# A change to a kernel

A Trainium2 kernel in raw Bass. Each change is traced through the code before it is run; then its result is given, and at the end why.

## The inputs

From the reference program:

~~~python
D_MODEL = 1024
BATCH = 1
SEQ = 256
DEPTH = 2
CHUNK = 64
N_A = DEPTH // 2
N_B = DEPTH - N_A
HGRN_EXPAND = 128
HGRN_HEADS = D_MODEL // 128
HGRN_FDIM = HGRN_HEADS * HGRN_EXPAND
HGRN_VDIM = D_MODEL // HGRN_HEADS
DIFF_HEADS = D_MODEL // 128
DIFF_HEAD_DIM = D_MODEL // DIFF_HEADS // 2
Q_BLOCK = 128
REL_BUCKETS = 32
REL_MAX_DIST = 128
D_FF = 4 * D_MODEL
EPS = 1e-6
NEG_INF = -1e30
DEPTH_2 = 1
PLE_DIM = 256
MIX_WIDTH = D_MODEL
ATTN_WIDTH = MIX_WIDTH // 2
CONV_WIDTH = MIX_WIDTH - ATTN_WIDTH
V_DIM = 64
NOPE_DIM = 64
ROPE_DIM = 32
N_ATTN_HEADS = ATTN_WIDTH // V_DIM
Q_RANK = D_MODEL // 4
KV_RANK = D_MODEL // 4
N_CONV_GROUPS = 8
CONV_K = 3
IN_COLS = Q_RANK + KV_RANK + ROPE_DIM + 3 * CONV_WIDTH
D_FF_2 = ((8 * D_MODEL // 3 + 255) // 256) * 256
ROPE_THETA = 10000.0
_drawn_inputs = setup_inputs
def setup_inputs(seed=0):
    out = dict(first_inputs(seed))
    for name, value in second_inputs(seed + 1).items():
        if name != "x":
            out[name + "_2"] = value
    return out
def setup_inputs(seed=0):
    import zlib
    import numpy as np
    out = dict(_drawn_inputs(seed))
    spreads = {}
    factors = {'b_norm_pre': 3.206,
     'q_norm_2': 8.0,
     'kv_norm_2': 3.491,
     'attn_group_norm_2': 3.529,
     'conv_group_norm_2': 3.605,
     'ffn_post_norm_2': 3.006,
     'ple_norm_2': 4.9}
    for name, (base, spread) in spreads.items():
        noise = np.random.default_rng([zlib.crc32(name.encode()), seed]).standard_normal(out[name].shape)
        drawn = base * np.exp(spread * noise) if base else spread * noise
        out[name] = __import__('jax').numpy.asarray(drawn.astype(out[name].dtype))
    for name, factor in factors.items():
        out[name] = (out[name] * factor).astype(out[name].dtype)
    return out
~~~

## The kernel

This version passes the check below. Parts that the changes do not touch are left out, as marked.

~~~python
import math
from contextlib import ExitStack
import numpy as np
import concourse.bass as bass
from concourse import mybir
F32 = mybir.dt.float32
F32R = mybir.dt.float32r
I32 = mybir.dt.int32
U32 = mybir.dt.uint32
ALU = mybir.AluOpType
ACT = mybir.ActivationFunctionType
AX = mybir.AxisListType
P = 128
D = 1024
S = 256
KT = D // P
FF = 4 * D
FF2 = 2816
HEADS = 8
CHUNK = 64
AH = 8
NOPE, ROPE, VD = 64, 32, 64
QD = NOPE + ROPE
RANK = D // 4
CONV = 512
EPS = 1e-6
# ... lines 27 to 76 left out
N_VEC = 118
# ... lines 78 to 80 left out
V_A_PRE = N_VEC + N_VEC2
N_DMA_VEC = len(VEC_ROWS) + 2
STREAM = [("q", 1, 4), ("f", 1, 4), ("i", 1, 4), ("g", 1, 4), ("a_out", 1, 4), ("up0", 1, 16), ("down0", 4, 4),
          ("k", 1, 4), ("v", 1, 4), ("bq", 1, 4), ("b_out", 1, 4), ("up1", 1, 16), ("down1", 4, 4),
# ... lines 85 to 100 stand in the diff
NORM, SQ0 = {}, {}
_s = 0
for _n, (_name, _pairs) in enumerate(NORM_LIST):
# ... lines 104 to 109 stand in the diff
XS0, XN0 = {}, {}
_s = _n = 0
for _name, _pairs in XS_LIST:
    XS0[_name], XN0[_name] = _s, _n
    _s += _pairs
    if _name in ("hgrn", "attn", "cq", "ckv", "p", "att", "conv"):
        _n += _pairs
N_LEVELS = 1 + len(LEVELS)
def layered_kernel(nc, a, out):
    ctx = ExitStack()
    with ctx:
# ... lines 121 to 133 left out
        xs = sb("xs", [P, KT, 2 * S], F32R)
        mo = sb("mo", [P, KT, S])
        sq = sb("sq", [P, KT, S])
        tmp = sb("tmp", [P, 2, 2, S])
        ms = sb("ms", [P, S])
        guess = sb("guess", [P, S])
        step = sb("step", [P, S])
        rstd = sb("rstd", [P, S])
        rstd2 = sb("rstd2", [P, S])
        fold = sb("fold", [P, S])
# ... lines 144 to 150 left out
        small = sb("small", [P, 64])
# ... lines 152 to 188 left out
        zc = over("zc", [P, 4, S], F32, 0)
# ... lines 190 to 204 left out
        ple = over("ple", [P, KT, S], F32, 10 * K8)
        rowbuf = over("rowbuf", [P, 2, D], F32, 0)
        ps = ctx.enter_context(nc.psum_tensor("ps", [P, 8, 512], F32))
        NS, B5, B6, B7 = 4, 5, 6, 7
        rel_dram = nc.dram_tensor("rel_rows", [16, REL], F32, kind="Internal").ap()
        def sem(name):
            return ctx.enter_context(nc.semaphore(name))
# ... lines 212 to 214 left out
        w_used = sem("w_used")
        small_ready = sem("small_ready")
        pair_copied = sem("pair_copied")
# ... lines 218 to 225 stand in the diff
        h_ready = sem("h_ready")
        h_first = sem("h_first")
# ... lines 228 to 231 left out
        dve_chain = sem("dve_chain")
# ... lines 233 to 237 left out
        rstd_ready = sem("rstd_ready")
        spread = sem("spread")
# ... lines 240 to 261 left out
        folded = sem("folded")
# ... lines 263 to 265 left out
        zc_ready = sem("zc_ready")
# ... lines 267 to 276 left out
        pg_sum, pg_sig, pg_mul = sem("pg_sum"), sem("pg_sig"), sem("pg_mul")
        row_turned, out_done = sem("row_turned"), sem("out_done")
# ... lines 279 to 284 stand in the diff
                e.wait_ge(h_head, r + 1)
            else:
                e.wait_ge(h_ready, 3 * r + j)
        def wait(e, s, v):
            if not isinstance(v, int) or v > 0:
                e.wait_ge(s, v)
        def times(e, n, body, peel=0):
# ... lines 292 to 301 left out
        def _(sp):
# ... lines 303 to 320 left out
            def square(name, w, n_units, col0=0, peel=0):
                def body(i):
                    for j in range(2):
                        for part in range(2):
                            load(name, (2, i), j, part, rows(w, 4 * P * part, 4, 256 * (2 * i + j) + col0, 256))
                times(sp, n_units // 2, body, peel)
# ... lines 327 to 370 left out
            def down2(i):
                for half in range(2):
                    for j in range(3):
                        for part in range(2):
                            nk = min(4, FF2 // P - 8 * j - 4 * part)
# ... lines 376 to 385 left out
        def _(pe):
            mm = nc.tensor.matmul
            def quantum(s, kt0, nk, last_kt, x, kind, pset, kk0=0):
                hi, lo = w_hi[:, s, :].rearrange("p (k n) -> p k n", k=4), w_lo[:, s, :].rearrange("p (k n) -> p k n", k=4)
                for kk in range(kk0, kk0 + nk):
                    kt = kt0 + kk
# ... lines 392 to 398 stand in the diff
                                o = mm(ps[:, bank, 0:S], lo[:, kk, w], x[:, kt, 0:S], start=False, stop=last)
                            else:
                                mm(ps[:, bank, 0:S], lo[:, kk, w], x[:, kt, 0:S], start=False, stop=False)
                                o = mm(ps[:, bank, :], hi[:, kk, w], x[:, kt, :], start=False, stop=last)
                        else:
                            xh = x[:, kt, n * P:(n + 1) * P]
                            xl = x[:, kt, S + n * P:S + (n + 1) * P]
                            mm(ps[:, bank, 0:S], xh, hi[:, kk, :], start=first, stop=False)
                            mm(ps[:, bank, 0:S], xh, lo[:, kk, :], start=False, stop=False)
                            o = mm(ps[:, bank, 0:S], xl, hi[:, kk, :], start=False, stop=last)
                return o
            def first_two(name, x, waits, mid=None):
                u, p = UNIT0[name], PAIR0[name]
                pe.wait_ge(pair_summed, p)
                for b, k2 in ((0, 0), (1, 0), (0, 1), (1, 1), (0, 2), (0, 3), (1, 2), (1, 3)):
# ... lines 414 to 422 left out
                    if b == 0 and k2 % 2:
                        o.then_inc(w_used, 1)
                    elif (b, k2) == (1, 3):
                        o.then_inc(w_used, 2)
# ... lines 427 to 432 stand in the diff
                def body(i):
# ... lines 434 to 436 left out
                    for b in range(body_pairs):
                        pr = i * body_pairs + b + p0
                        pset = (p0 + b) % 2
                        wait(pe, pair_summed, pr - 1)
                        for j in range(per):
                            du = b * per + j
                            for part in range(2):
                                u = u0 + du + i * (body_pairs * per)
                                s = slot_of(u0, du, part)
                                wait(pe, lo_ready, 2 * u + part + 1)
                                kt0 = 8 * j + 4 * part
# ... lines 448 to 454 stand in the diff
            def xs_wait(name):
                def w(kt0, nk):
                    pe.wait_ge(xs_ready, XS0[name] + (kt0 + nk) // 2)
                return w
            def sum_pair(name, j):
                s0, pairs = SQ0[name], SQ_PAIRS[name]
# ... lines 461 to 463 left out
                else:
                    pe.wait_ge(sq_ready, s0 + j + 1)
# ... lines 466 to 489 left out
            def setup_rest():
# ... lines 491 to 498 left out
                mm(ps[0:16, B6, :], relb[:, :], table[0:32, T_BUCKET:T_BUCKET + REL], start=True, stop=True)\
                    .then_inc(rel_mul, 1)
            pe.wait_ge(pre_ready, 1)
            stream("q", xs, pairs=8, waits=xs_wait("x"), mid=setup_rest, two=True)
            def turn_rstd(told):
                pe.wait_ge(rstd_ready, told)
                for m in range(2):
                    o = nc.tensor.transpose(ps[:, B7, m * P:(m + 1) * P], rstd[:, m * P:(m + 1) * P], ident)
                o.then_inc(rcol_turned, 1)
            turn_rstd(1)
            def level(n):
                k_side = hk if n == 0 else None
                if n > 0:
                    pe.wait_ge(lvl_mul, n)
# ... lines 513 to 516 left out
                for half in range(2):
                    for quad in range(2):
                        c = 4 * n + 2 * half + quad
                        wait(pe, lvl_taken, c - 3)
# ... lines 521 to 541 left out
            def one_pair(name, j, kind, x, waits=None):
                u, p = UNIT0[name] + j, PAIR0[name] + j
                wait(pe, pair_summed, p - 1)
                for part in range(2):
                    pe.wait_ge(lo_ready, 2 * u + part + 1)
                    if waits is not None:
                        waits(4 * part, 4)
                    quantum((2 * u + part) % SLOTS, 4 * part, 4, KT - 1, x, kind, p % 2).then_inc(w_used, 1)
            for j in range(4):
                one_pair("i", j, "tok", xs)
            for j in range(8):
                level(j)
                if j % 2 == 0:
                    one_pair("g", j // 2, "feat", xs)
            outer_level()
            pe.wait_ge(lvl_taken, 4 * N_LEVELS + 2)
            pe.wait_ge(pair_summed, PAIR0["i"] + 4)
            def spread_heads(name):
                pe.wait_ge(rstd_ready, 2 if name == "gate" else 4)
                for j in range(4):
                    for t in range(2):
                        o = mm(ps[:, j, t * S:(t + 1) * S], row_pick[:, 2 * j + t, :], rstd2[:, :],
                               start=True, stop=True)
                    o.then_inc(spread, 1)
            for j in range(4):
                wait(pe, o_copied, j - 1)
                for t in range(2):
# ... lines 569 to 571 left out
                    bank = B5 + j % 2
# ... lines 573 to 577 left out
            pe.wait_ge(pair_summed, PAIR0["g"] + 4)
# ... lines 579 to 581 left out
            stream("a_out", xs, waits=xs_wait("hgrn"), two=True)
            sums("a_post")
            stream("up0", xs, pairs=16, waits=xs_wait("m0"), mid=lambda: sums("m0_pre"), two=True)
            def us_wait(first):
                def w(kt0, nk):
                    pe.wait_ge(us_ready, first + (kt0 + nk) // 2)
                return w
            stream("down0", us, per=4, waits=us_wait(0), last_kt=FF // P - 1)
            sums("m0_post")
            stream("k", xs, waits=xs_wait("kv"), mid=lambda: sums("kv_b"), two=True)
            turn_rstd(3)
            stream("v", xs, kinds=("tok",))
            stream("bq", xs_b, waits=xs_wait("b"))
            pe.wait_ge(aq_ready, 4)
            pe.wait_ge(hankel_in, 16)
            pe.wait_ge(hankel_done, 2)
            def scores(c):
                hd, qt = c // 2, c % 2
                wait(pe, prob_ready, c - 3)
# ... lines 601 to 691 left out
            tiles = [("feat", [(2 * j * P, (2 * j + 1) * P), ((2 * j + 1) * P, (2 * j + 2) * P)]) for j in range(4)]
# ... lines 693 to 726 left out
            short("ple", xs_s, 4, tiles, "p")
# ... lines 728 to 744 left out
        def _(act):
            fn = nc.scalar.activation
            chain = [0]
            def link(ins):
                chain[0] += 1
                ins.then_inc(act_chain, 1)
                act.wait_ge(act_chain, chain[0])
            act.dma_start(table[:, 0:T_LEVEL], a["tables"][:, 0:T_LEVEL]).then_inc(tab_in, 16)
            def hi(unit, reg=0, stepu=0, part=0):
                if isinstance(reg, int):
                    unit, reg, stepu = unit + reg * stepu, 0, 0
                if unit >= N_UNITS:
                    return
                g0 = 2 * unit + part
                s = g0 % SLOTS
                act.wait_ge(raw_in[s], 16 * (g0 // SLOTS + 1) + reg * (8 * stepu))
                wait(act, w_used, g0 + 1 - SLOTS + reg * (2 * stepu))
                raw, dst = w_raw[:, s, :], w_hi[:, s, :]
                if unit == UNIT0["in2"] + 2 and stepu == 0:
                    r = raw[:, 0:4 * ROPE].rearrange("p (k n) -> p k n", k=4)
                    d = dst.rearrange("p (k c n) -> p k c n", k=4, c=8)
                    for c in range(3):
                        fn(d[:, :, c, :], r, ACT.Copy)
                    fn(d[:, :, 3, 0:16], r[:, :, 16:32], ACT.Copy)
                    fn(d[:, :, 3, 16:32], r[:, :, 0:16], ACT.Copy)
                    for c in range(4, 7):
                        fn(d[:, :, c, :], r, ACT.Copy)
                    o = fn(d[:, :, 7, :], r, ACT.Copy)
                elif unit == UNIT0["uq"] and stepu == 0:
                    r = raw[:, 0:AH * QD].rearrange("p (h n) -> p h n", h=AH)
                    d = dst.rearrange("p (h n) -> p h n", h=AH)
                    fn(d[:, :, 0:QD], r, ACT.Copy)
                    fn(d[:, :, QD:QD + 16], r[:, :, NOPE + 16:QD], ACT.Copy)
                    o = fn(d[:, :, QD + 16:P], r[:, :, NOPE:NOPE + 16], ACT.Copy)
                elif unit == UNIT0["ukv"] and stepu == 0:
                    r = raw.rearrange("p (h n) -> p h n", h=AH)
                    fn(dst[:, 0:AH * NOPE].rearrange("p (h n) -> p h n", h=AH), r[:, :, 0:NOPE], ACT.Copy)
                    o = fn(dst[:, AH * NOPE:].rearrange("p (h n) -> p h n", h=AH), r[:, :, NOPE:], ACT.Copy)
                else:
                    o = fn(dst, raw, ACT.Copy)
                o.then_inc(hi_ready, 1)
# ... lines 786 to 790 left out
            def steps(name, per=1, pairs=4, body_pairs=2, peel=0, post=None, copies=True, scale=1.0, root_of=None):
                u0, p0 = UNIT0[name], PAIR0[name]
# ... lines 793 to 806 left out
                peel = max(peel, int(root_of is not None))
                times(act, pairs // body_pairs, body, peel)
            def squares(name, src, ready_sem, ready, pairs=None, rows_src=None):
# ... lines 810 to 815 stand in the diff
                if ready_sem is not None:
                    act.wait_ge(ready_sem, ready)
# ... lines 818 to 828 stand in the diff
                        wait_h(act, r, j)
                    for t in (2 * j, 2 * j + 1):
                        o = fn(dst[:, t, 0:S], h[:, t, :], ACT.Copy, scale=vec[:, wcol + t:wcol + t + 1])
                    o.then_inc(xs_hi, 1)
            def take_heads(c):
                j = c % 4
                src = ps[:, B5 + j % 2 if c < 4 else B7, :].rearrange("p (a b) -> p a b", a=2)
# ... lines 836 to 839 left out
                act.wait_ge(sq_used, SQ0[name] + j - 3)
                fn(sq[:, 2 * k:2 * k + 2, :], src, ACT.Square).then_inc(sq_ready, 1)
                act.wait_ge(sq_ready, SQ0[name] + j + 1)
                act.sem_inc(o_copied, 1)
            def high(name, j, src, dst):
                act.wait_ge(xn_ready, XN0[name] + j + 1)
                fn(dst[:, 2 * j:2 * j + 2, 0:S], src[:, 2 * j:2 * j + 2, :], ACT.Copy).then_inc(xs_hi, 1)
            def residual(name_post, name_pre, r, wcol):
                root(name_post)
                high_w(xs, wcol, r)
                for j in range(4):
                    wait_h(act, r, j)
                    square(name_pre, j, h[:, 2 * j:2 * j + 2, :], None, 0)
            def root_tables():
# ... lines 854 to 865 stand in the diff
                hi(u + 2, part=0)
                if copies:
                    copy_second(None, w_used, 2 * (u + 1), p % 2, p - 1, scale)
# ... lines 869 to 874 stand in the diff
                if j:
# ... lines 876 to 883 left out
            fn(small[:, 8:16], small[:, 0:8], ACT.Exp).then_inc(lb_exp, 1)
# ... lines 885 to 888 left out
            def f_post(j):
# ... lines 890 to 895 left out
                for t in range(2):
                    o = fn(tb[:, 2 * j + t, :], tb[:, 2 * j + t, :], ACT.Ln, scale=small[:, 16 + 2 * j + t:17 + 2 * j + t],
                           bias=1.0)
# ... lines 899 to 940 left out
            root("gate")
# ... lines 942 to 963 stand in the diff
                    fn(us[:, bass.ds(2 * i, 2), 0:S], mo[:, 4 + 2 * (b % 2):6 + 2 * (b % 2), :], ACT.Copy)\
# ... lines 965 to 968 left out
            steps("up0", pairs=16, post=up_post(0), root_of="m0_pre")
# ... lines 970 to 980 left out
            def softmax_exp(c, maps, scale):
                act.wait_ge(max_ready, c + 1)
                keys = S if c % 2 else P
                for m in range(maps):
                    bank = c % 4 if maps == 2 else B5 + c % 2
                    o = fn(prob[:, c % 4, m, 0:keys], ps[:, bank, m * S:m * S + keys], ACT.Exp,
                           bias=smax[:, c % 4, m:m + 1], scale=scale, accum_out=ssum[:, c % 4, m:m + 1])
# ... lines 988 to 1011 left out
            steps("up1", pairs=16, post=up_post(16), root_of="m1_pre")
# ... lines 1013 to 1067 left out
            for j in range(4):
                short_copy("ple", j, j == 3)
                src, name = (lo_attn, "att") if j < 2 else (cy, "conv")
                act.wait_ge(xn_ready, XN0[name] + j % 2 + 1)
                fn(xs[:, 2 * j:2 * j + 2, 0:S], src[:, 2 * (j % 2):2 * (j % 2) + 2, :], ACT.Copy).then_inc(xs_hi, 1)
# ... lines 1073 to 1083 stand in the diff
                for b in range(2):
                    hi(u0 + b + 2, i, 2, 0)
# ... lines 1086 to 1090 left out
                    if b == 0:
                        act.wait_ge(gate_sum, 2 * i + 1)
                        fn(mo[:, 0:2, :], mo[:, 0:2, :], ACT.Silu).then_inc(gate_silu, 1)
                    else:
                        act.wait_ge(u_ready, i + 33)
                        fn(us[:, bass.ds(2 * i, 2), 0:S], mo[:, 4:6, :], ACT.Copy).then_inc(u_hi, 1)
# ... lines 1097 to 1111 left out
        def _(dve):
            v = nc.vector
            chain = [0]
            def link(ins):
                chain[0] += 1
                ins.then_inc(dve_chain, 1)
                dve.wait_ge(dve_chain, chain[0])
            def lo(unit, reg=0, stepu=0, part=0):
                if isinstance(reg, int):
                    unit, reg, stepu = unit + reg * stepu, 0, 0
                if unit >= N_UNITS:
                    return
                g0 = 2 * unit + part
                s = g0 % SLOTS
                dve.wait_ge(hi_ready, g0 + 1 + reg * (2 * stepu))
                raw, hi, dst = w_raw[:, s, :], w_hi[:, s, :].bitcast(F32), w_lo[:, s, :]
                def sub(d, x, y):
                    return v.tensor_tensor(d, x, y, ALU.subtract)
                if unit == UNIT0["in2"] + 2 and stepu == 0:
                    r = raw[:, 0:4 * ROPE].rearrange("p (k n) -> p k n", k=4)
                    d = dst.rearrange("p (k c n) -> p k c n", k=4, c=8)
                    g = hi.rearrange("p (k c n) -> p k c n", k=4, c=8)
                    for c in range(3):
                        sub(d[:, :, c, :], r, g[:, :, c, :])
                    sub(d[:, :, 3, 0:16], r[:, :, 16:32], g[:, :, 3, 0:16])
                    sub(d[:, :, 3, 16:32], r[:, :, 0:16], g[:, :, 3, 16:32])
                    for c in range(4, 8):
                        o = sub(d[:, :, c, :], r, g[:, :, c, :])
                elif unit == UNIT0["uq"] and stepu == 0:
                    r = raw[:, 0:AH * QD].rearrange("p (h n) -> p h n", h=AH)
                    d = dst.rearrange("p (h n) -> p h n", h=AH)
                    g = hi.rearrange("p (h n) -> p h n", h=AH)
                    sub(d[:, :, 0:QD], r, g[:, :, 0:QD])
                    sub(d[:, :, QD:QD + 16], r[:, :, NOPE + 16:QD], g[:, :, QD:QD + 16])
                    o = sub(d[:, :, QD + 16:P], r[:, :, NOPE:NOPE + 16], g[:, :, QD + 16:P])
                elif unit == UNIT0["ukv"] and stepu == 0:
                    r = raw.rearrange("p (h n) -> p h n", h=AH)
                    n0 = AH * NOPE
                    sub(dst[:, 0:n0].rearrange("p (h n) -> p h n", h=AH), r[:, :, 0:NOPE],
                        hi[:, 0:n0].rearrange("p (h n) -> p h n", h=AH))
                    o = sub(dst[:, n0:].rearrange("p (h n) -> p h n", h=AH), r[:, :, NOPE:],
                            hi[:, n0:].rearrange("p (h n) -> p h n", h=AH))
                else:
                    o = sub(dst, raw, hi)
                o.then_inc(lo_ready, 1)
# ... lines 1157 to 1170 left out
            def one_r(name, j, dst, done=None, pre=None, rows_=P, scale=None, low_late=False):
                u, p = UNIT0[name] + j, PAIR0[name] + j
                lo(u + 2, part=0)
                if pre is not None:
                    lo(u + 2, part=1)
                    pre()
                dve.wait_ge(pair_copied, COPY0[name] + j + 1)
                total(p % 2, dst, scale=scale).then_inc(pair_summed, 1)
                dve.wait_ge(pair_summed, p + 1)
                o = v.tensor_tensor(dst, dst, rstd2x(), ALU.mult)
                if done is not None:
                    o.then_inc(done, 1)
                if pre is None and not low_late:
                    lo(u + 2, part=1)
            def rstd2x(rows_=P, buf=None):
                return (rstd if buf is None else buf)[0:rows_, :].rearrange("p (a t) -> p a t", a=1)\
                    .broadcast_to([rows_, 2, S])
            def one_tok(name, j, dst):
                u, p = UNIT0[name] + j, PAIR0[name] + j
                lo(u + 2, part=0)
                dve.wait_ge(w_used, 2 * (u + 1))
                for m in range(2):
                    o = v.tensor_scalar(dst[:, m, :], ps[:, 2 * (p % 2) + m, 0:S], rcol[:, m:m + 1], None, ALU.mult)
                o.then_inc(pair_summed, 1)
                lo(u + 2, part=1)
# ... lines 1196 to 1205 stand in the diff
                o = v.scalar_tensor_tensor(dst[:, :], step[:, :], 1.5, guess[:, :], ALU.add, ALU.mult)
                if told:
                    o.then_inc(rstd_ready, 1)
                    told_count[0] += 1
                    dve.wait_ge(rstd_ready, told_count[0])
                else:
# ... lines 1212 to 1218 stand in the diff
                return v.scalar_tensor_tensor(dst[:, tile, :], src[:, tile, :], vec[:, wcol + tile:wcol + tile + 1],
                                              r[:, :], ALU.mult, ALU.mult)
# ... lines 1221 to 1227 left out
            def low_w(xname, wcol, dst, j):
                dve.wait_ge(xs_hi, XS0[xname] + j + 1)
                for t in (2 * j, 2 * j + 1):
                    o = v.scalar_tensor_tensor(dst[:, t, S:2 * S], h[:, t, :], vec[:, wcol + t:wcol + t + 1],
# ... lines 1232 to 1238 stand in the diff
                    if j == 0:
                        link(o)
                        v.tensor_tensor(h[:, 0:2, :], h[:, 0:2, :], mo[:, 0:2, :], ALU.add).then_inc(h_head, 1)
                    else:
                        o.then_inc(scaled, 1)
# ... lines 1244 to 1249 stand in the diff
                        low_w(xname, wnext, xs, j)
            for g in range(4):
# ... lines 1252 to 1254 left out
                if g == 1:
                    dve.wait_ge(pre_turned, 1)
# ... lines 1257 to 1272 stand in the diff
                dve.wait_ge(vec_ready, 1)
                lbv = vec[:, V_LB:V_LB + 8]
                v.tensor_tensor(small[:, 0:8], lbv, lbv, ALU.subtract).then_inc(lb_sub, 1)
# ... lines 1276 to 1403 left out
            for j in range(8):
# ... lines 1405 to 1408 left out
                    level_dif(j + 3)
                if j % 2 == 0:
# ... lines 1411 to 1417 stand in the diff
                    if name == "gate":
                        dve.wait_ge(gated, j + 1)
                    r = ps[:, j, :].rearrange("p (a b) -> p a b", a=2)
                    v.scalar_tensor_tensor(mo[:, pr, :], mo[:, pr, :], vec[:, wcol:wcol + 1], r, ALU.mult, ALU.mult)\
                        .then_inc(xn_ready, 1)
                    if j:
                        low(xname, j - 1, mo, xs)
                low(xname, 3, mo, xs)
            head_norms("gate", "hgrn", V_GATE, 0)
            def product_to_mo(name, per=1, folds=None):
                u0, p0, c0 = UNIT0[name], PAIR0[name], COPY0[name]
                for j in range(4):
# ... lines 1430 to 1443 stand in the diff
                    for b in range(2):
                        pset = (p0 + b) % 2
                        lo(u0 + b + 2, i, 2, 0)
                        dve.wait_ge(pair_copied, c0 + b + 1 + i * 2)
                        total(pset, mo[:, 2 * b:2 * b + 2, :]).then_inc(pair_summed, 1)
                        dve.wait_ge(pair_summed, p0 + b + 1 + i * 2)
# ... lines 1450 to 1453 left out
                        dve.wait_ge(u_hi, first + b + 1 + i * 2)
# ... lines 1455 to 1462 left out
            post("a_post", V_A_POST, 0, "m0", V_M0_PRE)
            up("up0", 0, "m0_pre")
# ... lines 1465 to 1471 stand in the diff
                    for k in range(4):
                        low_w("b", V_B_PRE, xs_b, k)
# ... lines 1474 to 1477 left out
            scale = (D // HEADS // 2) ** -0.5
# ... lines 1479 to 1504 left out
            def combine(c):
# ... lines 1506 to 1510 left out
                p0, p1 = prob[:, c % 4, 0, 0:keys], prob[:, c % 4, 1, 0:keys]
                link(v.tensor_scalar(p1, p1, srec[:, k, 1:2], None, ALU.mult))
                wait(dve, attn_turned, c - 3)
# ... lines 1514 to 1522 left out
            product_to_mo("b_out")
            post("b_post", V_B_POST, 2, "m1", V_M1_PRE)
# ... lines 1525 to 1531 stand in the diff
                dve.wait_ge(pair_summed, PAIR0["in2"] + 3)
                link(v.tensor_tensor(zr[:, :], zr[:, :], rstd[:, :], ALU.mult))
            one("in2", 2, None, take_kr)
            def narrow_scale(name, t0, wcol, dj):
                for t in range(2):
                    o = v.scalar_tensor_tensor(zc[:, t0 + t, :], zc[:, t0 + t, :], vec[:, wcol + t:wcol + t + 1],
                                               rstd2[:, :], ALU.mult, ALU.mult)
# ... lines 1539 to 1545 stand in the diff
            def short(name, j, dst, rows_=P):
                dve.wait_ge(pair_copied, COPY0[name] + j + 1)
                total((PAIR0[name] + j) % 2, dst, rows_).then_inc(pair_summed, 1)
            hr, sr, both = slice(NOPE, QD), slice(QD, P), slice(NOPE, P)
# ... lines 1550 to 1556 stand in the diff
                dve.wait_ge(pair_summed, PAIR0["uq"] + j + 1)
                v.tensor_tensor(q[both, :, :], q[both, :, :],
# ... lines 1559 to 1610 left out
            def take_heads(j):
                dve.wait_ge(o_ready, 8 + j + 1)
                src = ps[:, B7, :].rearrange("p (a b) -> p a b", a=2)
# ... lines 1614 to 1617 left out
            def mix_low(j):
                name, src = ("att", lo_attn) if j < 2 else ("conv", cy)
# ... lines 1620 to 1624 left out
            for c in range(16):
# ... lines 1626 to 1632 left out
                if c % 8 >= 3:
                    conv(c // 8, c % 8 - 3)
# ... lines 1635 to 1642 stand in the diff
                    if j < 2:
                        o = weigh(lo_attn, lo_attn, V_ATT, t, rstd2)
# ... lines 1645 to 1650 left out
            for part in range(2):
                lo(UNIT0["ple"] + 2, part=part)
# ... lines 1653 to 1663 stand in the diff
            post("mix_post", V_MIX_POST, 4, "f", V_F_PRE)
            u0, p0, c0 = UNIT0["gu"], PAIR0["gu"], COPY0["gu"]
            def gu_body(i):
                for b in range(2):
                    pset = (p0 + b) % 2
                    first = isinstance(i, int) and i == 0 and b == 0
# ... lines 1670 to 1676 stand in the diff
                    dve.wait_ge(pair_summed, p0 + b + 1 + i * 2)
                    v.tensor_tensor(x, x, rstd2x(), ALU.mult).then_inc(gate_sum, 1)
                    if not first:
                        lo(u0 + b + 2, i, 2, 1)
                    if b == 1:
                        dve.wait_ge(gate_sum, 2 + i * 2)
                        dve.wait_ge(gate_silu, i + 1)
                        v.tensor_tensor(mo[:, 4:6, :], mo[:, 0:2, :], mo[:, 2:4, :], ALU.mult).then_inc(u_ready, 1)
# ... lines 1685 to 1694 left out
            for j in range(4):
                one("pg", j, mo[:, 2 * j:2 * j + 2, :])
                dve.wait_ge(pair_summed, PAIR0["pg"] + j + 1)
# ... lines 1698 to 1701 left out
                v.tensor_tensor(h[:, pr, :], h[:, pr, :], mo[:, pr, :], ALU.add).then_inc(pg_mul, 1)
            for m in range(2):
                dve.wait_ge(row_turned, 2 * m + 2)
                v.tensor_copy(rowbuf[:, m, 512:1024], ps[:, 5 + 2 * m, :]).then_inc(row_copied[m], 1)
# ... lines 1706 to 1711 stand in the diff
                pool.dma_start(vrow[row:row + n, :], src.rearrange("(a b) -> a b", b=P)).then_inc(vec_in, 16)
                row += n
# ... lines 1714 to 1810 left out
~~~

## The check

Each version is built for the chip and then run in the instruction-level simulator with its race detector on. The run must end, and the outputs must be finite and agree with the reference within bounds. A version can fail by a data race, a semaphore race, a deadlock, NaN or inf, wrong values, a read of memory that it has not written, or a refusal by the build. The simulator fills memory that was never written with NaN and refuses most reads of bytes that still belong to an earlier tile.

## Change 1, to the kernel above

~~~diff
--- before.py
+++ after.py
@@ -85,16 +85,19 @@
           ("in2", 1, 5), ("uq", 0, 4), ("ukv", 0, 6), ("cx", 1, 4), ("ple", 0, 4), ("out2", 1, 4), ("gu", 1, 22),
           ("down2", 3, 4), ("pg", 1, 4)]
 TOKEN_MAJOR = {"i": 4, "v": 4, "ukv": 2}
+DIRECT_LAST = ("a_out", "down0", "b_out", "down1", "out2", "down2")
 UNIT0, PAIR0, COPY0 = {}, {}, {}
 _u = _p = _c = 0
 for _name, _per, _pairs in STREAM:
     UNIT0[_name], PAIR0[_name], COPY0[_name] = _u, _p, _c
     _u += _per * _pairs if _per else 1
     _p += _pairs
-    _c += _pairs - TOKEN_MAJOR.get(_name, 0)
+    _c += _pairs - TOKEN_MAJOR.get(_name, 0) - (_name in DIRECT_LAST)
 N_UNITS = _u
 SLOTS = 4
 QCOLS = 1024
+NEXT_UNIT = {"a_post": UNIT0["up0"], "m0_post": UNIT0["k"], "b_post": UNIT0["up1"], "m1_post": UNIT0["in2"],
+             "mix_post": UNIT0["gu"], "f_post": UNIT0["pg"]}
 NORM_LIST = [("x", 4), ("gate", 4), ("a_post", 4), ("m0_pre", 4), ("m0_post", 4), ("kv_b", 4), ("sub", 4),
              ("b_post", 4), ("m1_pre", 4), ("m1_post", 4), ("mix_pre", 4), ("cq", 1), ("ckv", 1), ("conv", 2),
              ("att", 2), ("ple", 4), ("mix_post", 4), ("f_pre", 4), ("f_post", 4)]
@@ -104,6 +107,7 @@
     NORM[_name], SQ0[_name] = _n, _s
     _s += _pairs
 SQ_PAIRS = dict(NORM_LIST)
+NORM_WIDTH = {"gate": P, "sub": P, "cq": RANK, "ckv": RANK, "att": CONV, "conv": CONV}
 PRE_ADDED = [x for x, pairs in NORM_LIST if pairs == 4 and x not in ("x", "gate", "sub")]
 XS_LIST = [("x", 4), ("hgrn", 4), ("m0", 4), ("kv", 4), ("b", 4), ("attn", 4), ("m1", 4), ("mix", 4),
            ("cq", 1), ("ckv", 1), ("p", 1), ("att", 2), ("conv", 2), ("f", 4), ("last", 4)]
@@ -218,8 +222,10 @@
         pair_summed = sem("pair_summed")
         sq_ready = sem("sq_ready")
         sq_used = sem("sq_used")
+        eps_ready = sem("eps_ready")
         sq_added = sem("sq_added")
         ms_ready = sem("ms_ready")
+        ln_ready = sem("ln_ready")
         guess_ready = sem("guess_ready")
         scaled = sem("scaled")
         h_head = sem("h_head")
@@ -279,6 +285,7 @@
         row_copied = [sem(f"row_copied{m}") for m in range(2)]
         block = ctx.enter_context(nc.Block())
         ident = table[:, T_IDENT:T_IDENT + P]
+        eps_col = small[:, 40:41]
         ones = table[:, T_ONES:T_ONES + P]
         def wait_h(e, r, j):
             if j == 0:
@@ -392,7 +399,12 @@
                     first, last = kt == 0, kt == last_kt
                     for n in range(2):
                         bank = 2 * pset + n
-                        if kind == "feat":
+                        if kind == "direct":
+                            w = slice(n * P, (n + 1) * P)
+                            mm(ps[:, bank, 0:S], hi[:, kk, w], x[:, kt, 0:S], start=first, stop=False)
+                            mm(ps[:, bank, 0:S], hi[:, kk, w], x[:, kt, S:2 * S], start=False, stop=False)
+                            o = mm(ps[:, bank, 0:S], lo[:, kk, w], x[:, kt, 0:S], start=False, stop=last)
+                        elif kind == "feat":
                             w = slice(n * P, (n + 1) * P)
                             if first:
                                 mm(ps[:, bank, :], hi[:, kk, w], x[:, kt, :], start=True, stop=False)
@@ -427,6 +439,9 @@
             def stream(name, x, kinds=("feat",), per=1, pairs=4, body_pairs=2, peel=0, last_kt=KT - 1, waits=None,
                        mid=None, two=False):
                 peel = max(peel, int(two))
+                direct = name in DIRECT_LAST
+                if direct:
+                    peel = pairs // body_pairs
                 u0, p0 = UNIT0[name], PAIR0[name]
                 if mid is not None:
                     peel = max(peel, 1)
@@ -448,7 +463,10 @@
                                 nk = min(4, last_kt + 1 - kt0)
                                 if waits is not None:
                                     waits(kt0, nk)
-                                quantum(s, kt0, nk, last_kt, x, kinds[b % len(kinds)], pset).then_inc(w_used, 1)
+                                kind = kinds[b % len(kinds)]
+                                if direct and i * body_pairs + b == pairs - 1:
+                                    kind = "direct"
+                                quantum(s, kt0, nk, last_kt, x, kind, pset).then_inc(w_used, 1)
                         if mid is not None and isinstance(i, int) and i == 0 and b == 0:
                             mid()
                 times(pe, pairs // body_pairs, body, peel)
@@ -810,6 +828,8 @@
                 s0 = SQ0[name]
                 for j in range(SQ_PAIRS[name] if pairs is None else pairs):
                     square(name, j, src[:, 2 * j:2 * j + 2, :], ready_sem, ready + j + 1)
+            def square_direct(name, unit, pair):
+                square(name, 3, ps[:, 2 * (pair % 2):2 * (pair % 2) + 2, 0:S], w_used, 2 * (unit + 1))
             def square(name, j, src, ready_sem, ready):
                 s0 = SQ0[name]
                 k = (s0 + j) % 4
@@ -818,11 +838,13 @@
                 wait(act, sq_used, s0 + j - 3)
                 fn(sq[:, 2 * k:2 * k + 2, :], src, ACT.Square).then_inc(sq_ready, 1)
             def root(name):
-                act.wait_ge(ms_ready, NORM[name] + 1)
-                link(fn(guess[:, :], ms[:, :], ACT.Ln))
+                act.wait_ge(sq_used, SQ0[name] + SQ_PAIRS[name])
+                fn(guess[:, :], ps[:, NS, 0:S], ACT.Ln, scale=1.0 / NORM_WIDTH.get(name, D), bias=eps_col)\
+                    .then_inc(ln_ready, 1)
+                act.wait_ge(ln_ready, NORM[name] + 1)
                 fn(guess[:, :], guess[:, :], ACT.Exp, scale=-0.5).then_inc(guess_ready, 1)
-            def high_w(dst, wcol, r):
-                for j in range(4):
+            def high_w(dst, wcol, r, pairs=range(4)):
+                for j in pairs:
                     if r is None:
                         act.wait_ge(h_first, j + 1)
                     else:
@@ -854,12 +876,10 @@
                 nc.scalar.preload_act_table_set("natural_log_exp_and_others")
             def silu_tables():
                 nc.scalar.preload_act_table_set("silu_and_others")
-            hi(0, part=0)
-            hi(0, part=1)
             act.wait_ge(pre_ready, 1)
-            high_w(xs, V_A_PRE, None)
-            hi(1, part=0)
-            hi(1, part=1)
+            for j in range(4):
+                high_w(xs, V_A_PRE, None, [j])
+                hi(j // 2, part=j % 2)
             squares("x", h, h_first, 0)
             def one(name, j, copies=True, scale=1.0):
                 u, p = UNIT0[name] + j, PAIR0[name] + j
@@ -869,6 +889,7 @@
                 hi(u + 2, part=1)
             root_tables()
             one("q", 0)
+            act.wait_ge(eps_ready, 1)
             root("x")
             silu_tables()
             for j in range(4):
@@ -942,22 +963,30 @@
             for j in range(4):
                 high("hgrn", j, mo, xs)
             def product_to_mo(name, post_name, copy_only=False):
-                for j in range(4):
+                for j in range(3):
                     one(name, j)
                     square(post_name, j, mo[:, 2 * j:2 * j + 2, :], pair_summed, PAIR0[name] + j + 1)
+                u = UNIT0[name] + 3
+                hi(u + 2, part=0)
+                square_direct(post_name, u, PAIR0[name] + 3)
+                hi(u + 2, part=1)
             def deep_to_mo(name, per, post_name, folds=None):
                 u0, p0 = UNIT0[name], PAIR0[name]
                 for j in range(4):
                     for q in range(per):
                         u = u0 + j * per + q
                         hi(u + 2, part=0)
-                        if q == per - 1:
+                        if q == per - 1 and j < 3:
                             copy_second(None, w_used, 2 * (u + 1), (p0 + j) % 2, p0 + j - 1)
+                        elif q == per - 1 and folds is None:
+                            square_direct(post_name, u, p0 + 3)
+                        elif q == per - 1:
+                            square(post_name, 3, mo[:, 6:8, :], pair_summed, p0 + 4)
                         hi(u + 2, part=1)
-                    if folds is None:
+                    if j < 3 and folds is None:
                         square(post_name, j, mo[:, 2 * j:2 * j + 2, :], pair_summed, p0 + j + 1)
-                    else:
-                        square(post_name, j, mo[:, 2 * j:2 * j + 2, :], folded, 4 * folds + j + 1)
+                    elif j < 3:
+                        square(post_name, j, mo[:, 2 * j:2 * j + 2, :], folded, 3 * folds + j + 1)
             def up_post(first):
                 def post(i, b):
                     act.wait_ge(u_ready, i + first + 1)
@@ -1073,11 +1102,14 @@
             for part in range(2):
                 hi(UNIT0["ple"] + 2, part=part)
             squares("ple", ple, pair_summed, PAIR0["ple"])
-            for j in range(4):
+            for j in range(3):
                 one("out2", j)
                 if j == 0:
                     root("ple")
                 square("mix_post", j, mo[:, 2 * j:2 * j + 2, :], pair_summed, PAIR0["out2"] + j + 1)
+            hi(UNIT0["out2"] + 5, part=0)
+            square_direct("mix_post", UNIT0["out2"] + 3, PAIR0["out2"] + 3)
+            hi(UNIT0["out2"] + 5, part=1)
             residual("mix_post", "f_pre", 4, V_F_PRE)
             u0, p0 = UNIT0["gu"], PAIR0["gu"]
             def gu_body(i):
@@ -1196,10 +1228,10 @@
             def take_rcol(n):
                 dve.wait_ge(rcol_turned, n)
                 link(v.tensor_copy(rcol[:, :], ps[:, B7, 0:S:P]))
-            def norm(name, width, dst=None, told=False):
+            def norm(name, dst=None, told=False):
                 dst = rstd if dst is None else dst
-                dve.wait_ge(sq_used, SQ0[name] + SQ_PAIRS[name])
-                v.tensor_scalar(ms[:, :], ps[:, NS, 0:S], 1.0 / width, EPS, ALU.mult, ALU.add).then_inc(ms_ready, 1)
+                dve.wait_ge(ln_ready, NORM[name] + 1)
+                v.tensor_scalar(ms[:, :], ps[:, NS, 0:S], 1.0 / NORM_WIDTH.get(name, D), EPS, ALU.mult, ALU.add).then_inc(ms_ready, 1)
                 dve.wait_ge(guess_ready, NORM[name] + 1)
                 link(v.scalar_tensor_tensor(step[:, :], ms[:, :], -0.5, guess[:, :], ALU.mult, ALU.mult))
                 link(v.tensor_tensor(step[:, :], step[:, :], guess[:, :], ALU.mult))
@@ -1212,7 +1244,7 @@
                     link(o)
             told_count = [0]
             def mlp_norm(name):
-                norm(name, D)
+                norm(name)
                 link(v.tensor_tensor(fold[:, :], rstd[:, :], rstd[:, :], ALU.mult))
             def weigh(dst, src, wcol, tile, r=None):
                 r = rstd if r is None else r
@@ -1232,7 +1264,8 @@
                                                dst[:, t, 0:S].bitcast(F32), ALU.mult, ALU.subtract)
                 o.then_inc(xs_ready, 1)
             def post(name, wcol, r, xname=None, wnext=None):
-                norm(name, D)
+                norm(name)
+                following = NEXT_UNIT[name]
                 for j in range(4):
                     weigh(mo, mo, wcol, 2 * j)
                     o = weigh(mo, mo, wcol, 2 * j + 1)
@@ -1244,6 +1277,7 @@
                     if j == 1 and xname is not None:
                         dve.wait_ge(h_head, r + 1)
                         low_w(xname, wnext, xs, 0)
+                lo(following + 1, part=1)
                 if xname is not None:
                     for j in range(1, 4):
                         dve.wait_ge(h_ready, 3 * r + j)
@@ -1257,16 +1291,11 @@
                     v.tensor_copy(vec[:, V_A_PRE:V_A_PRE + KT], ps[:, 3, 0:KT]).then_inc(pre_ready, 1)
             dve.wait_ge(pre_ready, 1)
             dve.wait_ge(h_first, 4)
-            lo(0, part=0)
-            low_w("x", V_A_PRE, xs, 0)
-            low_w("x", V_A_PRE, xs, 1)
-            lo(0, part=1)
-            low_w("x", V_A_PRE, xs, 2)
-            low_w("x", V_A_PRE, xs, 3)
-            lo(1, part=0)
-            lo(1, part=1)
+            for j in range(4):
+                low_w("x", V_A_PRE, xs, j)
+                lo(j // 2, part=j % 2)
             def first_norm():
-                norm("x", D, told=True)
+                norm("x", told=True)
             def small_work():
                 dve.wait_ge(vec_turned, 1)
                 v.tensor_copy(vec[:, 0:V_A_PRE], ps[:, B5, 0:V_A_PRE]).then_inc(vec_ready, 1)
@@ -1411,7 +1440,7 @@
                     one_r("g", j // 2, hg[:, j:j + 2, :], done=g_raw, low_late=True)
             level_take(N_LEVELS)
             def head_norms(name, xname, wcol, told):
-                norm(name, P, dst=rstd2, told=True)
+                norm(name, dst=rstd2, told=True)
                 for j in range(4):
                     pr = slice(2 * j, 2 * j + 2)
                     dve.wait_ge(spread, told + j + 1)
@@ -1430,14 +1459,27 @@
                     for q in range(per):
                         u = u0 + j * per + q
                         lo(u + 2, part=0)
+                        x = mo[:, 2 * j:2 * j + 2, :]
+                        if q == per - 1 and j == 3:
+                            take_direct(u, p0 + 3, {"a_out": "a_post", "b_out": "b_post", "down2": "f_post"}.get(name), folds is not None)
+                            return
                         if q == per - 1:
                             dve.wait_ge(pair_copied, c0 + j + 1)
-                            x = mo[:, 2 * j:2 * j + 2, :]
                             total((p0 + j) % 2, x).then_inc(pair_summed, 1)
                             if folds is not None:
                                 dve.wait_ge(pair_summed, p0 + j + 1)
                                 v.tensor_tensor(x, x, rstd2x(buf=fold), ALU.mult).then_inc(folded, 1)
                         lo(u + 2, part=1)
+            def take_direct(u, p, post_name, folds=False):
+                src = ps[:, 2 * (p % 2):2 * (p % 2) + 2, 0:S]
+                if not folds:
+                    dve.wait_ge(sq_ready, SQ0[post_name] + 4)
+                if folds:
+                    dve.wait_ge(w_used, 2 * (u + 1))
+                    o = v.tensor_tensor(mo[:, 6:8, :], src, rstd2x(buf=fold), ALU.mult)
+                else:
+                    o = v.tensor_copy(mo[:, 6:8, :], src)
+                o.then_inc(pair_summed, 1)
             def up(name, first, pre_name):
                 u0, p0, c0 = UNIT0[name], PAIR0[name], COPY0[name]
                 def body(i):
@@ -1465,7 +1507,7 @@
             product_to_mo("down0", per=4, folds=0)
             post("m0_post", V_M0_POST, 1, "kv", V_KV)
             def kv_norm():
-                norm("kv_b", D, told=True)
+                norm("kv_b", told=True)
             for j in range(4):
                 one_r("k", j, ak[:, 2 * j:2 * j + 2, :], pre=kv_norm if j == 0 else None)
                 if j == 0:
@@ -1525,7 +1567,7 @@
             up("up1", 16, "m1_pre")
             product_to_mo("down1", per=4, folds=1)
             post("m1_post", V_M1_POST, 3, "mix", V_MIX_PRE)
-            one_r("in2", 0, zc[:, 0:2, :], done=zc_ready, pre=lambda: norm("mix_pre", D))
+            one_r("in2", 0, zc[:, 0:2, :], done=zc_ready, pre=lambda: norm("mix_pre"))
             one_r("in2", 1, zc[:, 2:4, :], done=zc_ready)
             def take_kr(pset):
                 v.tensor_tensor(zr[:, :], ps[:, 2 * pset, 0:S], tmp[:, pset, 0, :], ALU.add).then_inc(pair_summed, 1)
@@ -1539,7 +1581,7 @@
                 o.then_inc(xn_ready, 1)
                 dve.wait_ge(xn_ready, XN0[name] + 1)
                 low(name, 0, zc, xs_s, t0 // 2, dj)
-            norm("cq", RANK, dst=rstd2)
+            norm("cq", dst=rstd2)
             narrow_scale("cq", 0, V_Q, 0)
             one_r("in2", 3, cb[:, 0:2, :])
             one_r("in2", 4, cb[:, 2:4, :])
@@ -1550,7 +1592,7 @@
             for j in range(4):
                 short("uq", j, lq[:, 2 * j:2 * j + 2, :])
                 if j == 1:
-                    norm("ckv", RANK, dst=rstd2)
+                    norm("ckv", dst=rstd2)
             narrow_scale("ckv", 2, V_KV2, 1)
             for j in range(4):
                 q = lq[:, 2 * j:2 * j + 2, :]
@@ -1635,8 +1677,8 @@
                 if c % 4 == 2 and c >= 6:
                     take_heads((c - 6) // 4)
             take_heads(3)
-            norm("conv", CONV)
-            norm("att", CONV, dst=rstd2)
+            norm("conv")
+            norm("att", dst=rstd2)
             for j in range(4):
                 short("ple", j, ple[:, 2 * j:2 * j + 2, :])
                 for t in (2 * j, 2 * j + 1):
@@ -1653,11 +1695,14 @@
             for j in range(4):
                 u, p = UNIT0["out2"] + j, PAIR0["out2"] + j
                 lo(u + 2, part=0)
+                if j == 3:
+                    take_direct(u, p, "mix_post")
+                    break
                 dve.wait_ge(pair_copied, COPY0["out2"] + j + 1)
                 total(p % 2, mo[:, 2 * j:2 * j + 2, :]).then_inc(pair_summed, 1)
                 lo(u + 2, part=1)
                 if j == 0:
-                    norm("ple", D, dst=rstd2)
+                    norm("ple", dst=rstd2)
                 if j < 3:
                     for t in range(3 * j, min(3 * j + 3, KT)):
                         weigh(ple, ple, V_PLE, t, rstd2)
@@ -1670,7 +1715,7 @@
                     lo(u0 + b + 2, i, 2, 0)
                     if first:
                         lo(u0 + b + 2, i, 2, 1)
-                        norm("f_pre", D)
+                        norm("f_pre")
                     dve.wait_ge(pair_copied, c0 + b + 1 + i * 2)
                     x = mo[:, 2 * b:2 * b + 2, :]
                     total(pset, x).then_inc(pair_summed, 1)
@@ -1706,6 +1751,7 @@
         @block.gpsimd
         def _(pool):
             g = nc.gpsimd
+            g.memset(eps_col, EPS).then_inc(eps_ready, 1)
             row = 0
             for name, which, n in VEC_ROWS:
                 src = a[name] if which is None else a[name][which]
~~~

### Trace

1. Hunks in order.
- Tables: `DIRECT_LAST`, COPY0 one smaller per listed stream, `NEXT_UNIT`, `NORM_WIDTH`.
- Semaphores `eps_ready` and `ln_ready`; `eps_col` = `small[:, 40:41]`.
- PE: kind "direct" writes banks 2*pset+n, columns 0:S; `stream` peels fully for those names.
- ACT: `square_direct` reads PSUM; `root` reads `ps[:, NS, 0:S]` itself, waiting on `sq_used` in place of `ms_ready`; `high_w` takes a pair list; startup interleaves `hi`.
- ACT: `product_to_mo`, `deep_to_mo` and `out2` drop the fourth copy; folded base becomes 3*folds.
- DVE: `norm` waits `ln_ready`, takes width from the table; `post` gains `lo(following + 1, part=1)`; startup reorders `lo`; `take_direct`; `out2` breaks at j == 3; call sites lose width.
- Pool: memset of `eps_col`, incrementing `eps_ready`.

2. Tables. For "a_out", pairs 0..2 are copied, so COPY0 of the next stream moves by 3. ACT calls `one` for j in range(3), and DVE waits `COPY0 + j + 1` for j = 0..2 only, then `take_direct`. Producer and consumer counts agree. `NEXT_UNIT["a_post"]` is UNIT0["up0"], that is u0 + 4; the skipped `lo(u+2, part=1)` had u = u0 + 3, so u + 2 = u0 + 5 = following + 1. The same half unit is converted, only later.

3. Direct matmul. Does the narrower output leave terms out? At kt = 0 the "feat" form writes hi·[xh|xl] over 512 columns and adds lo·xh. "direct" puts hi·xh with `start=first`, hi·xl and lo·xh all into columns 0:S, so the sum is complete in PSUM and no `tmp` copy is needed. Full peeling makes `i` an int, so `i * body_pairs + b == pairs - 1` picks exactly pair 3.

4. `square_direct` against `take_direct`. ACT waits `w_used` to 2*(unit+1), all eight or more k-tiles done, then squares into `sq` and increments `sq_ready`. DVE, unfolded, waits `sq_ready >= SQ0[post_name] + 4` before reading the same two banks. ACT and DVE therefore do not read one bank together. The bank is released by `pair_summed`, which follows the DVE read, and that follows the ACT read. In the folded case only DVE reads PSUM; ACT squares `mo[:, 6:8, :]` after `pair_summed >= p0 + 4`. `folded` rises by 3 per down stream: down1 (folds = 1) waits 3+1..3+3. The name lookup gives None for down0 and down1, but `folds is not None` is true there, so None is never an index.

5. `eps_col`: the memset increments `eps_ready`, and ACT waits `eps_ready >= 1` before `root("x")`, the first use. Its engine and memory are legal: GpSimd writing SBUF. Other uses of `small` columns beyond 23 are in left-out lines.

6. Startup. `high_w(..., [j])` runs j = 0..3, each followed by `hi(0,0)`, `hi(0,1)`, `hi(1,0)`, `hi(1,1)`. DVE `low_w` j waits `xs_hi >= XS0 + j + 1`, then `lo` for the same half unit waits `hi_ready`. Neither engine waits for a later item of the other; no cycle.

7. `norm` and `root`, first trip, "x", NORM 0. ACT: wait `sq_used >= 4`; Ln from NS to `guess`, `ln_ready` = 1; wait `ln_ready >= 1`; Exp, `guess_ready` = 1. DVE: wait `ln_ready >= 1`; tensor_scalar writes `ms`, `ms_ready` = 1; wait `guess_ready >= 1`; then `link(v.scalar_tensor_tensor(step[:, :], ms[:, :], -0.5, guess[:, :], ...))` reads `ms`.
Question: what orders the `ms` write before the `ms` read? Removed from `root` is `act.wait_ge(ms_ready, NORM[name] + 1)`. Before the change that line made the chain: `ms` write → `ms_ready` → ACT Ln → Exp → `guess_ready` → DVE. Now `guess_ready` descends from `sq_used` and `ln_ready` only, and both can be complete while the tensor_scalar is still in flight. DVE itself never waits on `ms_ready` in `norm`, and no `link` stands on the `ms` instruction.

8. Does the shared queue close it? The two are consecutive Vector instructions, the second reading all 256 columns the first wrote. The Trainium skill, VectorE page, says that the drain between Vector ops does not make a same-engine read-after-write safe: the tail of a tile just written was measured stale without a semaphore. The kernel also follows that rule: `link` makes the engine wait on the completion of `step` before each next use. Both instructions are on partitions 0..127, so no quadrant hold is involved either. The pair stays unordered, on every norm from "x" onward, whatever the schedule.

9. `guess` reuse. ACT's Ln for norm n+1 overwrites `guess`, which DVE reads until the last op of norm n. For a_post → m0_pre the squares of `h` depend on the finished `rstd`, so that is ordered by data. For "conv" then "att", DVE calls them back to back; "att" squares need not depend on the conv norm. The NS release visible in the printed lines is `ms_ready`, which precedes the DVE reads of `guess`. The PE and ACT lines between are left out, so this remains a possible second race.

10. NS bank readers: DVE's read follows `ln_ready`, so ACT and DVE reads of NS do not overlap within a norm. `ms_ready` still follows both reads.

11. Weighing. Counts, banks and operand forms hold. The unordered read of `ms` in `norm` occurs at the very first norm and in all later ones, with no line supplying the wait that `root` lost. The possible `guess` overwrite comes much later. The race detector should stop the run at `ms` in the "x" norm; were it blind to same-engine pairs, values would likely be right or slightly stale. The forecast is a data race.

Verdict before the run: it fails with a data race (chance of passing: 10 in 100).

### Result

The version failed with a data race.

~~~text
RaceCondition: Single-core race (core 0)
READ(ms_57) without proper synchronization with prior op WRITE(ms_57) which is DVE instruction #20, but this READ is only synchronized with DVE instructions through #16.
Prior Instruction I-7755 : DVE TensorScalarPtr wait:S[ln_ready]>=1 out=[dt.float32@ms_57_set:[[256, 128], [1, 256]]] in=[dt.float32@ps_set+2048:[[4096, 128], [1, 256]], 0.0009765625, 0.000001] op0=AluOpType.mult reverse0=False op1=AluOpType.add reverse1=False apply_transpose=False is_tensor_scalar_addr=False is_scalar_tensor_tensor=False is_tensor_tensor_scan=False negate_second_output=False  update:S[ms_ready]++1
Current Instruction I-7757 : DVE TensorScalarPtr wait:S[guess_ready]>=1 out=[dt.float32@step_59_set:[[256, 128], [1, 256]]] in=[dt.float32@ms_57_set:[[256, 128], [1, 256]], -0.5, dt.float32@guess_58_set:[[256, 128], [1, 256]]] op0=AluOpType.mult reverse0=False op1=AluOpType.mult reverse1=False apply_transpose=False is_tensor_scalar_addr=False is_scalar_tensor_tensor=True is_tensor_tensor_scan=False negate_second_output=False  update:S[dve_chain]++1
~~~

## Trying a fix

Steps 7 and 8 found it: I-7755 writes `ms` as DVE #20, while I-7757, waiting `guess_ready`, is synchronized through #16. `norm` must wait for its own `ms_ready`. Step 9's likely `guess` overwrite lost its guard with the same `root` wait; `norm_done` supplies that order.

~~~diff
--- before.py
+++ after.py
@@ -227,4 +227,5 @@
         ms_ready = sem("ms_ready")
         ln_ready = sem("ln_ready")
+        norm_done = sem("norm_done")
         guess_ready = sem("guess_ready")
         scaled = sem("scaled")
@@ -839,4 +840,5 @@
                 fn(sq[:, 2 * k:2 * k + 2, :], src, ACT.Square).then_inc(sq_ready, 1)
             def root(name):
+                wait(act, norm_done, NORM[name])
                 act.wait_ge(sq_used, SQ0[name] + SQ_PAIRS[name])
                 fn(guess[:, :], ps[:, NS, 0:S], ACT.Ln, scale=1.0 / NORM_WIDTH.get(name, D), bias=eps_col)\
@@ -1233,4 +1235,5 @@
                 dve.wait_ge(ln_ready, NORM[name] + 1)
                 v.tensor_scalar(ms[:, :], ps[:, NS, 0:S], 1.0 / NORM_WIDTH.get(name, D), EPS, ALU.mult, ALU.add).then_inc(ms_ready, 1)
+                dve.wait_ge(ms_ready, NORM[name] + 1)
                 dve.wait_ge(guess_ready, NORM[name] + 1)
                 link(v.scalar_tensor_tensor(step[:, :], ms[:, :], -0.5, guess[:, :], ALU.mult, ALU.mult))
@@ -1243,4 +1246,5 @@
                 else:
                     link(o)
+                dve.sem_inc(norm_done, 1)
             told_count = [0]
             def mlp_norm(name):
~~~

The DVE wait orders the `ms` write before its read. `norm_done` rises after the final `guess` read completes, and `root` waits only for the preceding norm, a weaker demand than the removed current `ms_ready`, so no new cycle is expected. One more semaphore must fit, and norm order must match NORM. The remaining risk is a hidden fault, such as use of `small` column 40 in left-out lines or a direct-pair buffer race. Chance of passing: 77 in 100.

The patched version passed the check.

The patched version passed the simulator's check, and it was not run on a chip. That confirms the four edits together; no run tested the `norm_done` pair alone, so the need for it is not proven. The `ms_ready` wait cures the reported fault. `norm_done` keeps ACT's Ln of each norm behind the preceding norm's end on DVE, an order that the removed `ms_ready` wait in `root` also gave. The direct pairs and `root`'s own PSUM read stay.

## Why change 1 failed

The deciding rule is in the Trainium skill's VectorE page: a Vector read of what the preceding Vector instruction wrote needs a semaphore, since a tile's tail was measured stale without one. Before the change the round trip through ACT protected the read: `root` waited on `ms_ready`, and its Exp then released DVE through `guess_ready`. The hazard is real on a chip. No run shows how often the Exp would finish late enough to hide it here.

The trace in hindsight. Steps 7 and 8 decided the case, and they hold. Step 5 left other `small` columns to left-out lines, and step 9 left the `guess` overwrite open for the same reason. No run shows that overwrite in the failing version, because the run stopped at `ms`. The patched version excludes it: `wait(act, norm_done, NORM[name])` holds the Ln until the previous norm's last read of `guess` is complete. The pass supports, in the simulator only, the closures in steps 2, 3, 4 and 6 on counts, banks and startup order. Step 11's remark on likely values was a guess.

To carry over. When a change removes a cross-engine wait because its engine no longer reads the buffer, list what else was ordered through it: later reads by the producing engine itself, and writes by the waiting engine to buffers that the producing engine may still be reading. A Vector read of bytes the preceding Vector instruction wrote needs an explicit drain or a wait that follows from the completion of that write, such as one on its own semaphore or through another engine that waited for it.
